# A change to a kernel

A Trainium2 kernel in Tile. Each change is traced through the code before it is run; then its result is given, and at the end why.

## The inputs

From the reference program:

~~~python
D_MODEL = 1024
BATCH = 1
SEQ = 2048
DEPTH = 1
DEC_BATCH = 1
DEC_SEQ = 512
PAST_LEN = 128
GRID_W = 64
D_MIX = D_MODEL
N_MIXERS = 4
GROUP_W = D_MIX // N_MIXERS
HEAD_DIM = 64
GROUP_HEADS = GROUP_W // HEAD_DIM
EPS = 1e-6
SGU_CHUNK = 128
DN_HEADS = GROUP_HEADS
DN_DK = HEAD_DIM
DN_DV = HEAD_DIM
DN_CHUNK = 64
CONV_K = 5
DN_CONV_CH = DN_HEADS * (2 * DN_DK + DN_DV)
ATT_HEADS = GROUP_HEADS
ATT_KV_HEADS = 2
ATT_QBLOCK = 128
ROPE_THETA = 10000.0
ROPE_AXIS_DIM = HEAD_DIM // 2
ROPE_FREQS = ROPE_AXIS_DIM // 2
POOL_WINDOWS = (2, 4, 8, 16)
POOL_GROUP = GROUP_W // len(POOL_WINDOWS)
IN_WIDTHS = (
    GROUP_W, GROUP_W, GROUP_W,
    DN_HEADS * DN_DK, DN_HEADS * DN_DK, DN_HEADS * DN_DV,
    DN_HEADS * DN_DV, 2 * DN_HEADS, 2 * DN_HEADS,
    ATT_HEADS * HEAD_DIM, ATT_KV_HEADS * HEAD_DIM,
    ATT_KV_HEADS * HEAD_DIM, ATT_HEADS * HEAD_DIM,
    GROUP_W, GROUP_W,
)
IN_COLS = sum(IN_WIDTHS)
kernel_name = "hybrid_parallel_group_encoder"
~~~

The reference program's inputs, by name, type and shape:

~~~text
x_prompt: float32 [1, 2048, 1024]
x_sample: float32 [1, 512, 1024]
norm_w: float32 [1, 1024]
w_in: float32 [1, 1024, 3088]
sgu_w: float32 [1, 4, 128, 128]
sgu_b: float32 [1, 4, 128]
conv_w: float32 [1, 5, 768]
a_log: float32 [1, 2, 4]
dt_bias: float32 [1, 2, 4]
dn_norm_w: float32 [1, 64]
q_norm_w: float32 [1, 64]
k_norm_w: float32 [1, 64]
pool_w: float32 [1, 4, 64, 64]
pool_scale: float32 [1, 256]
w_out: float32 [1, 1024, 1024]
~~~

## The kernel

This version passes the check below. Parts that the changes do not touch are left out, as marked.

~~~python
from contextlib import ExitStack
import concourse.bass as bass
import concourse.tile as tile
from concourse import mybir
from concourse._compat import with_exitstack
F32 = mybir.dt.float32
F16 = mybir.dt.float16
I32 = mybir.dt.int32
AF = mybir.ActivationFunctionType
ALU = mybir.AluOpType
AX = mybir.AxisListType
PSUM = bass.MemoryType.PSUM
DRAM = bass.MemoryType.DRAM
WS = 256.0
IWS = 1.0 / WS
MS = 1.0 / 16.0
EPS = 1e-6
KSC = 16.0
SSC = 8.0
DSC = 16.0
EARLY = 4
NAA = 5
LAG = 4
KBV = 1
E8 = 4
CVA = 0
REST = 28
PST = 1
LOWER = -2000000
NBB = 0
PAIR = ""
ZT = "tmp"
RT = "tmp"
MID = 3
URG = 4000000
MAGIC = float(0x5F3759DF)
PASS = (("C", "D", "E", "cz1", "cz0"), ("QA", "QB", "az0", "au0", "bz1"), ("dz1", "dz0", "bz0", "az1", "au1"))
class Trunk:
    BANKS = dict(A=("a0", "a1"), B=("b0", "b1"), C=("c",), CE=("c", "e"), D=("d0", "d1"), E=("e",),
                 S=("a0", "a1", "b1"), O=("b0",), M=("c", "d1", "d0"), X=("e",), P=("a0", "a1", "e"),
                 AA=("a0", "a1", "d0"), F=("a0", "a1"), NA=("a0", "a1"), B0=("b0", "b1", "c", "e"), S0=("a0", "a1"), M0=("c", "b1"), X0=("e",),
                 M2=("c", "d1"), X1=("e", "d0"), X2=("e", "d0", "a0", "a1", "b1", "c"), S2=("a0", "a1", "b1"))
    def __init__(self, tc, NP, NS, ins, outs):
        self.tc, self.nc = tc, tc.nc
        self.I, self.O = ins, outs
        self.turn, self.pools = {}, []
        self.NP, self.NS = NP, NS
        self.T = NP + NS
        self.NB, self.NT = self.T // 512, self.T // 128
        self.seqs = [(0, NP), (NP, NS)]
        self.first = {s // 512 for s, n in self.seqs}
        self.last = {(s + n) // 512 - 1 for s, n in self.seqs}
    def rsqrt_pool(self, pool, y, x, shape, tag):
        G, V = self.nc.gpsimd, self.nc.vector
        t = pool.tile(shape, F32, tag=tag + "_t", name=tag + "_t", bufs=2)
        V.tensor_scalar(y.bitcast(I32), x.bitcast(I32), -0.5, MAGIC, op0=ALU.mult, op1=ALU.add)
        for _ in range(3):
            G.tensor_tensor(t, y, y, op=ALU.mult)
            G.tensor_tensor(t, t, x, op=ALU.mult)
            G.tensor_scalar(t, t, -0.5, 1.5, op0=ALU.mult, op1=ALU.add)
            G.tensor_tensor(y, t, y, op=ALU.mult)
    def rsqrt(self, pool, y, x, shape, tag):
        V = self.nc.vector
        t = pool.tile(shape, F32, tag=tag + "_t", name=tag + "_t", bufs=2)
        V.tensor_scalar(y.bitcast(I32), x.bitcast(I32), -0.5, MAGIC, op0=ALU.mult, op1=ALU.add)
        for _ in range(3):
            V.tensor_tensor(t, y, y, op=ALU.mult)
            V.scalar_tensor_tensor(t, t, -0.5, x, op0=ALU.mult, op1=ALU.mult)
            last = V.scalar_tensor_tensor(y, t, 1.5, y, op0=ALU.add, op1=ALU.mult)
        return last.ins
    def pool(self, ctx, name, bufs=1, side="left"):
        p = ctx.enter_context(self.tc.tile_pool(name=name, bufs=bufs, side=side, reuse_waits="tile"))
        self.pools.append((name, p))
        return p
    def split3(self, parts, x, V=None):
        V = V or self.nc.vector
        for i, p in enumerate(parts):
            V.tensor_copy(p, x)
            if i < 2:
                V.tensor_tensor(x, x, p, op=ALU.subtract)
    def bank(self, tag, shape, name):
        g = self.BANKS[tag]
        self.turn[tag] = self.turn.get(tag, -1) + 1
        return self.ps.tile(shape, F32, tag=g[self.turn[tag] % len(g)], name=name, bufs=1)
    def split_w(self, pool, src, cols, tag, stage=None):
        nc = self.nc
        t = pool.tile([128, 2, 8, cols], F16, tag=tag, name=tag)
        for c in range(0, cols, 128):
            n = min(128, cols - c)
            w = self.stage() if stage is None else stage
            nc.sync.dma_start(w[:, :, :n], src[:, c:c + n].rearrange("(k p) c -> p k c", p=128))
            self.split_w_sb(t[:, :, :, c:c + n], w[:, :, :n])
        return t
    def stage(self):
        return self.st.tile([128, 8, 128], F32, tag="wst", name="wst")
    def split_w_sb(self, t, w):
        nc = self.nc
        nc.scalar.activation(t[:, 0], w, AF.Copy, scale=WS)
        nc.vector.scalar_tensor_tensor(t[:, 1], w, WS, t[:, 0], op0=ALU.mult, op1=ALU.subtract)
    def mm_fm(self, ps, w, x):
        *_, last = self.mm_parts(ps, w, x)
        return last
    def mm_parts(self, ps, w, x):
        for k in range(8):
            for i, (a, b) in enumerate(((0, 0), (1, 0), (0, 1))):
                xk = x[k][:, b, :] if isinstance(x, list) else x[:, b, k, :]
                mm = self.nc.tensor.matmul(ps, w[:, a, k, :], xk, start=k + i == 0, stop=k == 7 and i == 2)
            yield mm.ins
    def mm_fm2(self, ps, w, x, mid=None):
        for k in range(8):
            for p, v in zip(ps, w):
                for i, (a, b) in enumerate(((0, 0), (1, 0), (0, 1))):
                    mm = self.nc.tensor.matmul(p, v[:, a, k, :], x[k][:, b, :], start=k + i == 0, stop=k == 7 and i == 2)
            if mid and k == MID:
                mid(mm.ins)
        return mm.ins
    def consts(self, ctx):
        tc, nc, I = self.tc, self.nc, self.I
        self.cp = cp = self.pool(ctx, "const")
        self.nw = cp.tile([128, 8], F32, name="nw")
        self.ident = cp.tile([128, 128], F32, name="ident")
        self.ps = ctx.enter_context(tc.tile_pool(name="psum", bufs=1, space=PSUM))
        self.dram = ctx.enter_context(tc.tile_pool(name="dram", bufs=1, space=DRAM))
        NB, NT = self.NB, self.NT
        d = self.dram
        self.XS = [d.tile([128, 2, 8, 512], F16, name=f"xs{b}") for b in range(NB)]
        self.KX = [d.tile([4, 3, 64, 4, 2, 128], F16, name=f"kx{b}") for b in range(NB)]
        self.KV = [d.tile([4, 128, 512], F32, name=f"kv{b}") for b in range(NB)]
        self.MIX = [[d.tile([128, 2, 512], F16, name=f"mix{b}_{f}") for f in range(8)] for b in range(NB)]
        self.DG = [d.tile([128, 1024], F32, name=f"dg{b}") for b in range(NB)]
        self.XL = [d.tile([128, 1024], F32, name=f"xl{b}") for b in range(NB)]
        self.OD = [d.tile([128, 4, 256], F32, name=f"od{b}") for b in range(NB)]
        self.AT = [[d.tile([128, 2, 512], F16, name=f"at{t}_{i}") for i in range(2)] for t in range(NT)]
        self.SZ = [[d.tile([128, 512], F32, name=f"sz{b}_{f}") for f in range(4)] for b in range(NB)]
        self.QS = [d.tile([2, 4, 64, 512], F16, name=f"qs{b}") for b in range(NB)]
        self.KS = [d.tile([2, 2, 64, 512], F16, name=f"ks{b}") for b in range(NB)]
        self.TT = [[d.tile([128, 2, 512], F16, name=f"tt{t}_{i}") for i in range(2)] for t in range(NT)]
        self.DIF = [[d.tile([128, 512], F32, name=f"dif{b}_{f}") for f in range(2)] for b in range(NB)]
        self.MXD = [[d.tile([128, 512], F32, name=f"mxd{b}_{f}") for f in range(2)] for b in range(NB)]
        self.VT = [d.tile([128, 4, 260], F16, name=f"vt{b}") for b in range(NB)]
        self.LCJ = cp.tile([128, NT, 8], F32, name="lcj")
        self.C16 = cp.tile([128, NT, 3, 8], F16, name="c16")
        self.EG = [cp.tile([128, NT, 4], F32, name=f"eg{i}") for i in range(2)]
        self.NEG = [cp.tile([128, NT, 4], F32, name=f"neg{i}") for i in range(2)]
        self.KDS = [cp.tile([128, NT, 4], F32, name=f"kds{i}") for i in range(2)]
        self.EGT = cp.tile([128, NT, 8], F32, name="egt")
        self.RQK = cp.tile([128, NT, 8], F32, name="rqk")
    def load(self, name, shape, src=None, pool=None):
        t = (pool or self.cp).tile(shape, F32, tag=name, name=name)
        self.nc.sync.dma_start(t, self.I[name] if src is None else src)
        return t
    def late_consts(self, p):
        nc, I, cp = self.nc, self.I, self.cp
# ... lines 154 to 159 left out
        for i, n in enumerate(("negf", "negb")):
            t = cp.tile([128, 128], F16, tag=n + "h", name=n)
            nc.gpsimd.dma_start(t, I[n])
            self.neg.append(t)
        self.id16 = cp.tile([128, 128], F16, name="id16")
        nc.vector.tensor_copy(self.id16, self.ident)
        self.dnw = cp.tile([128, 1], F32, name="dnw")
# ... lines 167 to 169 left out
        self.sel = cp.tile([24, 8], F16, name="sel")
        nc.gpsimd.dma_start(self.sel, I["sel"])
    def phase1(self):
        tc, nc, I = self.tc, self.nc, self.I
        V, A, G, PE = nc.vector, nc.scalar, nc.gpsimd, nc.tensor
        NB = self.NB
        with ExitStack() as ctx:
            P = lambda n, b: self.pool(ctx, n, b, "right")
            xp, ho, sp, rp = P("x1", 5), P("h1o", 1), P("s1", 2), P("raw", 2)
            wp, he, ep, gp = P("w1", 1), P("h1e", 1), P("e1", 2), P("gt", 1)
            W, C = {}, {}
            def get_w(c, stage=None):
                if c not in W:
                    if c == "tm":
                        W[c] = self.split_w(wp, I["wtm"], 400, "wtm")
                    else:
                        W[c] = self.split_w(wp, I["wg1"][:, c * 128:(c + 1) * 128], 128, f"w1_{c}", stage)
                return W[c]
            def sgu_consts():
                C["w"] = sgu = gp.tile([128, 4, 128], F32, name="sgu")
                nc.sync.dma_start(sgu, I["sguT"])
                C["b"] = sgb = gp.tile([128, 2, 128], F32, name="sgb")
                for h in range(4):
                    nc.sync.dma_start(sgb[(h % 2) * 64:(h % 2) * 64 + 64, h // 2, :],
                                      I["sgu_b"][h:h + 1, :].to_broadcast([64, 128]))
            raws, sums = {}, {}
            def row_sums(b):
                ss = sums[b] = sp.tile([128, 4], F32, tag="ssx", name="ssx")
                for tt in range(4):
                    t0 = b * 512 + tt * 128
                    xm = sp.tile([128, 1024], F32, tag="xm", name="xm")
                    nc.sync.dma_start(xm, I["x"][t0:t0 + 128, :])
                    A.activation(xm, xm, AF.Square, accum_out=ss[:, tt:tt + 1])
            def load_x(b):
                xt = []
                def load_xt(k):
                    if b == 0 and k > 4:
                        xk = ep.tile([128, 512], F32, tag="cv", name="xt") if k < 7 else \
                            ep.tile([128, 512], F32, tag="sq", name="xt", bufs=1)
                    else:
                        xk = xp.tile([128, 512], F32, tag="xt", name="xt")
                    nc.sync.dma_start(xk, I["xT"][k * 128:(k + 1) * 128, b * 512:(b + 1) * 512])
                    xt.append(xk)
                if b == 0:
                    r0 = rp.tile([128, 6, 516], F32, tag="raw", name="sq0")
                    x0 = rp.tile([128, 6, 516], F32, tag="raw", name="sq1")
# ... lines 216 to 232 left out
                    ss = sp.tile([128, 4], F32, tag="ss0", name="ss0")
# ... lines 234 to 241 left out
                r = sp.tile([128, 4], F32, tag="rx", name="rx")
# ... lines 243 to 247 left out
                xs = (ho if b % 2 else he).tile([128, 2, 8, 512], F16, tag="xs", name="xs")
# ... lines 249 to 257 left out
            def conv(b):
# ... lines 259 to 261 left out
                for ct in range(6):
                    cv = ep.tile([128, 512], F32, tag="cv", name="cv")
# ... lines 264 to 270 left out
                    if ct < 4:
                        s, pair = 1 - ct // 2, ct % 2
                        dst = cv if s else ep.tile([128, 512], F32, tag=f"k{pair}", name="k", bufs=1)
# ... lines 274 to 276 left out
                        hl = ep.tile([128, 2, 512], F16, tag="hl", name="hl")
# ... lines 278 to 286 left out
                        sq = ep.tile([128, 512], F32, tag="sq", name="sq", bufs=1)
# ... lines 288 to 291 left out
                    else:
                        v = ep.tile([128, 512], F32, tag=f"v{ct}", name="v", bufs=1)
                        C["silu"] = A.activation(v, cv, AF.Silu).ins
                        vs.append(v)
                x8 = ep.tile([128, 4, 8], F32, tag="x8", name="x8")
                V.tensor_scalar(x8[:, :, 4:8], sq_ps, EPS, None, op0=ALU.add)
                kv = ep.tile([128, 4, 2, 4, 64], F32, tag="kv", name="kv", bufs=1)
                heads = lambda x: x.rearrange("p (a b) d -> p a b d", a=2)
                turned = lambda x: x.rearrange("p b a d -> p a b d")
                def turn(t2, parts):
                    tp = self.bank("B", [128, 2, 2, 2, 64], "tp")
                    for i in range(2):
                        for pr in range(2):
                            tt = 2 * t2 + i
                            PE.transpose(tp[:, i, pr].rearrange("p a d -> p (a d)"),
                                         parts[pr][:, tt * 128:(tt + 1) * 128], self.ident)
                    return tp
                for t2 in range(2):
                    tp = turn(t2, keys)
                    sq = ep.tile([128, 2, 4, 64], F32, tag="sq", name="sqk", bufs=1)
# ... lines 312 to 320 left out
                vsc = ep.tile([128, 4, 4], F32, tag="vsc", name="vsc")
# ... lines 322 to 330 left out
            def qkv(b, xs):
                raw = rp.tile([128, 6, 516], F32, tag="raw", name="raw")
# ... lines 333 to 346 left out
            def tmajor(b, xs):
                w = get_w("tm")
                av = ep.tile([128, 4, 256], F32, tag="av", name="av", bufs=1)
                vt = ep.tile([128, 4, 2, 130], F16, tag="vt", name="vt", bufs=1)
# ... lines 351 to 368 left out
                sq = sp.tile([128, 16, 64], F32, tag="xm", name="sqa")
                A.activation(sq.rearrange("p a d -> p (a d)"), av.rearrange("p a d -> p (a d)"), AF.Square)
                s4 = sp.tile([128, 16], F32, tag="s4", name="s4")
                V.tensor_reduce(s4, sq, axis=AX.X, op=ALU.add)
                V.tensor_scalar(s4, s4, 1.0 / 64.0, EPS, op0=ALU.mult, op1=ALU.add)
                r4 = ep.tile([128, 16], F32, tag="r4", name="r4")
# ... lines 375 to 378 left out
            def sgu_mix(b, av):
                for ft in range(2):
                    mx = self.bank("D", [128, 4, 128], "mx")
                    for tt in range(4):
                        for hh in range(2):
                            h = 2 * ft + hh
                            PE.matmul(mx[hh * 64:(hh + 1) * 64, tt, :], av[:, tt, h * 64:(h + 1) * 64],
                                      C["w"][:, h, :], start=True, stop=True)
                    t1 = ep.tile([128, 4, 128], F32, tag="sq", name="t1", bufs=1)
                    V.tensor_tensor(t1, mx, C["b"][:, ft:ft + 1, :].to_broadcast([128, 4, 128]), op=ALU.add)
                    nc.sync.dma_start(self.MXD[b][ft], t1.rearrange("p t i -> p (t i)"))
            self.BA = gp.tile([128, self.NT, 16], F32, name="ba")
            self.ones = gp.tile([128, 128], F32, name="ones")
# ... lines 392 to 394 left out
            early = ho.tile([128, 2, 8, 512], F16, tag="xs", name="early").bitcast(F32).rearrange(
# ... lines 396 to 416 left out
    def gates(self, p):
        tc, nc, I = self.tc, self.nc, self.I
        V, A, G, PE = nc.vector, nc.scalar, nc.gpsimd, nc.tensor
        n, ts = self.NT, slice(0, self.NT)
        sh = [128, n, 8]
        be, al = self.BA[:, ts, 0:8], self.BA[:, ts, 8:16]
        T = lambda name, shape: p.tile(shape, F32, tag=name, name=name)
        dt = T("dt", [128, 8])
        nc.sync.dma_start(dt, I["dt_bias"].rearrange("(o c) -> o c", o=1).to_broadcast([128, 8]))
        na = T("na", [128, 8])
        nc.sync.dma_start(na, I["a_log"].rearrange("(o c) -> o c", o=1).to_broadcast([128, 8]))
        A.activation(na, na, AF.Exp)
        b = T("b", sh)
        V.tensor_scalar(b, be, -80.0, -1.0, op0=ALU.max, op1=ALU.mult)
        A.activation(b, b, AF.Exp)
        V.tensor_scalar(b, b, 1.0, None, op0=ALU.add)
        V.reciprocal(b, b)
        xa, e, u, l = (T(name, sh) for name in ("xa", "e", "u", "l"))
        bc = lambda t: t.unsqueeze(1).to_broadcast(sh)
        V.tensor_tensor(xa, al, bc(dt), op=ALU.add)
        V.scalar_tensor_tensor(e, xa, -1.0, xa, op0=ALU.mult, op1=ALU.min)
        A.activation(e, e, AF.Exp)
        V.tensor_scalar(u, e, 1.0, None, op0=ALU.add)
        A.activation(l, u, AF.Ln)
        V.scalar_tensor_tensor(u, u, -1.0, e, op0=ALU.add, op1=ALU.subtract)
        V.tensor_tensor(l, l, u, op=ALU.subtract)
        V.scalar_tensor_tensor(l, xa, 0.0, l, op0=ALU.max, op1=ALU.add)
        g = l
        V.scalar_tensor_tensor(g, l, -1.0, bc(na), op0=ALU.mult, op1=ALU.mult)
        rk = self.RQK[:, ts, 0:4]
        rk2 = T("rk2", [128, n, 4])
        V.tensor_tensor(rk2, rk, rk, op=ALU.mult)
        lams = b
        V.tensor_tensor(lams.rearrange("p t (i h) -> p t i h", i=2), b.rearrange("p t (i h) -> p t i h", i=2),
                        rk2.unsqueeze(2).to_broadcast([128, n, 2, 4]), op=ALU.mult)
        lcj = self.LCJ[:, ts]
        V.tensor_scalar(lcj, lams, 1e-37, None, op0=ALU.max)
        ln = A.activation(lcj, lcj, AF.Ln).ins
        with tc.issue_after(ln):
            for i in range(2):
                lam = lams[:, :, i * 4:i * 4 + 4]
                for m, dst in ((self.mg[i], self.EG[i]), (self.lg[i], self.KDS[i])):
                    q = self.bank("D", [128, n, 4], "gq")
                    PE.matmul(q, m, g[:, :, i * 4:i * 4 + 4], start=True, stop=True)
                    A.activation(dst[:, ts], q, AF.Exp)
                q = self.bank("D", [128, n, 4], "gc")
                PE.matmul(q, self.mc[i], g[:, :, i * 4:i * 4 + 4], start=True, stop=True)
                V.tensor_tensor(lcj[:, :, i * 4:i * 4 + 4], lcj[:, :, i * 4:i * 4 + 4], q, op=ALU.subtract)
                c = T("c", [128, n, 4])
                V.tensor_copy(c, q)
                self.split3([self.C16[:, ts, k, i * 4:i * 4 + 4] for k in range(3)], c)
                V.tensor_scalar(self.EG[i][:, ts], self.EG[i][:, ts], 1.0 / (KSC * SSC), None, op0=ALU.mult)
                V.tensor_scalar(self.NEG[i][:, ts], self.EG[i][:, ts], -1.0, None, op0=ALU.mult)
                V.scalar_tensor_tensor(self.KDS[i][:, ts], self.KDS[i][:, ts], DSC, lam, op0=ALU.mult, op1=ALU.mult)
            q = self.bank("D", [128, n, 8], "gtot")
            PE.matmul(q.rearrange("p t c -> p (t c)"), self.ones, g.rearrange("p t c -> p (t c)"), start=True, stop=True)
            A.activation(self.EGT[:, ts], q, AF.Exp)
    SRC = ("bz0", "bz1", "QA", "QB", "C", "D", "cz0", "cz1", "dz0", "dz1", "au0", "au1", "az0", "az1")
    def fold(self):
        nc, I, G, PE, A = self.nc, self.I, self.nc.gpsimd, self.nc.tensor, self.nc.scalar
        self.late = []
        self.W2, self.folded, self.nw2 = {}, {}, 0
        bd = self.wp.tile([128, 2, 128], F32, name="bd")
        G.memset(bd, 0.0)
        for g in range(4):
            r = slice((g % 2) * 64, (g % 2) * 64 + 64)
            nc.sync.dma_start(bd[r, g // 2, r], I["pool_w"][g])
        self.bd = bd
    def weights(self, *names):
        nc, I, PE, A = self.nc, self.I, self.nc.tensor, self.nc.scalar
# ... lines 487 to 493 left out
        for n in names:
            self.W2[n] = self.wp.tile([128, 2, 8, 128], F16, tag=f"w2_{self.nw2 % 5}", name="w2")
# ... lines 496 to 512 left out
    def phase2(self, names, ep, shared, stop=None):
        tc, nc, I = self.tc, self.nc, self.I
        V, A, G, PE = nc.vector, nc.scalar, nc.gpsimd, nc.tensor
        NB, W = self.NB, self.W2
        if "qw" not in vars(self):
            wp = self.wp
            self.qw = qw = wp.tile([128, 4], F32, name="qw")
# ... lines 520 to 522 left out
            self.pedge = wp.tile([128, 2, 2, 8], F32, name="pedge")
            nc.sync.dma_start(self.pedge, I["pedge"])
            self.pinv = wp.tile([128, 2], F32, name="pinv")
            nc.sync.dma_start(self.pinv, I["pinv"])
            self.rexp, self.blk = [], wp.tile([128, 8], F32, name="blk")
            nc.sync.dma_start(self.blk, I["blk"])
            for h in (4, 2):
                self.rexp.append(wp.tile([3 * h, 128], F16, name=f"rexp{h}"))
                nc.gpsimd.dma_start(self.rexp[-1], I[f"rexp{h}"])
            self.psc = wp.tile([128, 2], F32, name="psc")
            nc.sync.dma_start(self.psc, I["pool_scale"].rearrange("(f p) -> p f", p=128))
        qw, pedge, pinv, rexp, blk = self.qw, self.pedge, self.pinv, self.rexp, self.blk
        def tmp(name, tag):
            return ep.tile([128, 528], F32, tag=tag, name=name, bufs=2)
        def tmp512(name, tag="tmp"):
            return tmp(name, tag)[:, 0:512]
        pools = {}, {}
        def parts(acc, n, xs):
            for ins in self.mm_parts(acc, W[n], xs):
                yield
            later(ins)
        def gate(n, xs, dst, tags, acc=None):
            if acc is None:
                acc = self.bank(tags, [128, 512], "accz")
                yield from parts(acc, n, xs)
            A.activation(dst, acc, AF.Tanh, scale=0.5 * IWS)
            V.scalar_tensor_tensor(dst, dst, 1.0, acc, op0=ALU.add, op1=ALU.mult)
        def norm_sums(sq, h):
            sb = self.bank("NA", [128, 512], "ssp")
            for tt in range(4):
                PE.matmul(sb[:, tt * h:tt * h + h], sq[:, tt * 128:tt * 128 + 128], blk[:, 0:4] if h == 4 else blk[:, 4:6],
                          start=True, stop=True)
            s = ep.tile([128, 4, h], F32, tag=f"s{h}", name="s")
            V.tensor_scalar(s.rearrange("p t h -> p (t h)"), sb[:, 0:4 * h], 1.0 / 64.0, EPS, op0=ALU.mult, op1=ALU.add)
            r = ep.tile([128, 4, h], F32, tag=f"r{h}", name="r")
            self.rsqrt_pool(ep, r, s, [128, 4, h], f"r{h}")
            r16 = ep.tile([128, 4, 3, h], F16, tag=f"r16{h}", name="r16")
            self.split3([r16[:, :, i, :] for i in range(3)], r, G)
            return r16
        def norm_turn(r16, h):
            sb = self.bank("NA", [128, 512], "turned")
            for tt in range(4):
                PE.matmul(sb[0:3 * h, tt * 128:tt * 128 + 128], r16[:, tt].rearrange("p i h -> p (i h)"), self.id16,
                          start=True, stop=True)
            rt = ep.tile([12, 512], F16, tag="rt16", name="rt16", bufs=1)
            A.activation(rt[0:3 * h], sb[0:3 * h, :], AF.Copy)
            return rt
        def norm_spread(rt, h):
            rb = self.bank("NA", [128, 512], "rb")
            PE.matmul(rb, rexp[0 if h == 4 else 1], rt[0:3 * h], start=True, stop=True)
            return rb
        def pool_block(b, f):
            x = pools[f].pop(b)
            lo, hi, every = slice(0, 64), slice(64, 128), slice(0, 128)
            def add(o, i, r, a, c, w):
                n, j = 512 + 2 * w, 8 - w
                G.tensor_tensor(o[r, j:j + n], i[r, j - a:j - a + n], i[r, j + c:j + c + n], op=ALU.add)
            sg, sh = tmp("sg", "pw"), tmp("sh", "pw")
            if f == 0:
                add(sg, x, every, 1, 0, 1)
                add(sh, sg, hi, 1, 1, 0)
            else:
                add(sg, x, every, 1, 0, 7)
                add(sh, sg, every, 1, 1, 6)
                add(sg, sh, every, 2, 2, 4)
                add(sh, sg, hi, 4, 4, 0)
            for r, y in ((lo, sg), (hi, sh)):
                if b in self.first:
                    G.tensor_tensor(y[r, 8:16], y[r, 8:16], pedge[r, f, 0, :], op=ALU.mult)
                if b in self.last:
                    G.tensor_tensor(y[r, 512:520], y[r, 512:520], pedge[r, f, 1, :], op=ALU.mult)
                V.scalar_tensor_tensor(sg[r, 8:520], y[r, 8:520], pinv[r, f:f + 1], x[r, 8:520],
                                       op0=ALU.mult, op1=ALU.subtract)
            nc.sync.dma_start(self.DIF[b][f], sg[:, 8:520])
        def new_raw(b, f):
            raw = pools[f][b] = ep.tile([128, 528], F32, tag=f"raw{f}", name="rawp")
            return raw
        def pool_ready(b, f):
            raw = pools[f][b]
            if b in self.first:
                G.memset(raw[:, 0:8], 0.0)
            else:
                before = pools[f][b - 1]
                G.tensor_copy(raw[:, 0:8], before[:, 512:520])
                G.tensor_copy(before[:, 520:528], raw[:, 8:16])
                pool_block(b - 1, f)
            if b in self.last:
                G.memset(raw[:, 520:528], 0.0)
                pool_block(b, f)
        def store_qk(dst, s):
            if s.shape[2] == 2:
                for half in range(2):
                    for hl in range(2):
                        nc.sync.dma_start(dst[hl, :, half * 32:half * 32 + 32, :], s[:, hl, half, :])
            else:
                for half in range(2):
                    for hl in range(2):
                        nc.sync.dma_start(dst[hl, :, half * 32:half * 32 + 32, :], s[half * 64:half * 64 + 64, hl, 0, :])
        def rope_q(a, c, cs):
            t = [tmp512("rt", RT) for _ in range(2)]
            V.tensor_tensor(t[0], a, cs[:, 1], op=ALU.mult)
            V.tensor_tensor(t[1], c, cs[:, 1], op=ALU.mult)
            V.tensor_tensor(a, a, cs[:, 0], op=ALU.mult)
            V.tensor_tensor(c, c, cs[:, 0], op=ALU.mult)
            V.tensor_tensor(a, a, t[1], op=ALU.subtract)
            V.tensor_tensor(c, c, t[0], op=ALU.add)
        def finish_q(b, q, rt):
            s = ep.tile([128, 2, 2, 512], F16, tag="qk16", name="q16", bufs=1)
            with urgent():
                rb = norm_spread(rt, 4)
                for i in range(2):
                    V.tensor_tensor(q[i], q[i], rb, op=ALU.mult)
            for i in range(2):
                A.activation(s[:, 0, i], q[i], AF.Copy)
                V.tensor_tensor(s[:, 1, i], q[i], s[:, 0, i], op=ALU.subtract)
            store_qk(self.QS[b], s)
        def rope_k(kt, ks, cs):
            V.scalar_tensor_tensor(kt, kt, qw[:, 2:3], cs[:, 0], op0=ALU.mult, op1=ALU.mult)
            V.scalar_tensor_tensor(ks, ks, qw[:, 3:4], cs[:, 1], op0=ALU.mult, op1=ALU.mult)
            G.tensor_tensor(kt, kt, ks, op=ALU.add)
        def finish_k(b, kt, rt):
            s = ep.tile([128, 2, 2, 512], F16, tag="qk16", name="k16", bufs=1)[:, :, 0:1]
            with urgent():
                rb = norm_spread(rt, 2)
                V.tensor_tensor(kt, kt, rb, op=ALU.mult)
            A.activation(s[:, 0, 0], kt, AF.Copy)
            G.tensor_tensor(s[:, 1, 0], kt, s[:, 0, 0], op=ALU.subtract)
            store_qk(self.KS[b], s)
        def later(ins):
            if late:
                with tc.issue_after(ins):
                    late.pop(0)()
        urgent = lambda: tc.high_priority(offset=URG)
        late = self.late
        def load_xs(b):
            xs = []
            for k in range(8):
                x = self.xp.tile([128, 2, 512], F16, tag="xs2", name="xs2", bufs=8)
                nc.sync.dma_start(x, self.XS[b][:, :, k, :])
                xs.append(x)
            return xs
        def gates(b, xs=None):
            tags = tags_of(b)
            xs = xs or load_xs(b)
            for n in names:
                if n[0] in "bc":
                    z = tmp512("zz", ZT)
                    yield from gate(n, xs, z, tags)
                    nc.sync.dma_start(self.SZ[b]["bc".index(n[0]) * 2 + int(n[2])], z)
                    continue
                if n[:2] not in ("az", "dz"):
                    continue
                ft = int(n[2])
                ld = tmp512("ld")
                nc.sync.dma_start(ld, (self.MXD if n[0] == "a" else self.DIF)[b][ft])
                z = tmp512("gz", "pw")
                yield from gate(n, xs, z, tags)
                if n[0] == "a":
                    acc = self.bank(tags, [128, 512], "accu")
                    yield from parts(acc, f"au{ft}", xs)
                    V.tensor_tensor(ld, ld, acc, op=ALU.mult)
                    G.tensor_tensor(ld, ld, z, op=ALU.mult)
                    self.store_mix(ep, b, ft, ld, 2.0 ** -17, shared)
                else:
                    V.scalar_tensor_tensor(z, ld, self.psc[:, ft:ft + 1], z, op0=ALU.mult, op1=ALU.mult)
                    self.store_mix(ep, b, 6 + ft, z, 2.0 ** -9, shared)
        def tags_of(b):
            if not shared:
                return ("A", "A", "X0", "X0", "X0")[b]
            return "AA" if names is PASS[0] and b < NAA else "A"
        def chain(sq, h, finish):
            st = {}
            def first():
                with urgent():
                    st["r"] = norm_sums(sq, h)
            def turn():
                with urgent():
                    st["r"] = norm_turn(st["r"], h)
            late.extend([first, turn, lambda: finish(st["r"])])
        for b in range(NB if stop is None else stop):
# ... lines 703 to 709 left out
            def col(n):
                acc = self.bank(tags, [128, 512], "accq")
                return acc, self.mm_fm(acc, W[n], xs)
            if "QA" in names or "C" in names:
                t0 = b * 512 - (0 if b * 512 < self.NP else self.NP)
                cs = ep.tile([128, 2, 512], F32, tag="cs", name="cs", bufs=1)
                nc.sync.dma_start(cs, I["rope"][:, :, t0:t0 + 512])
            if "QA" in names:
                q = [ep.tile([128, 512], F32, tag=f"q{i}", name="q", bufs=1) for i in range(2)]
                sqs = []
                for i, n in enumerate(("QA", "QB")):
                    acc, mm = col(n)
                    sqs.append(tmp512("sq"))
                    A.activation(sqs[i], acc, AF.Square, scale=IWS)
                    A.activation(q[i], acc, AF.Copy, scale=qw[:, i:i + 1])
                    later(mm)
                G.tensor_tensor(sqs[0], sqs[0], sqs[1], op=ALU.add)
                rope_q(q[0], q[1], cs)
                chain(sqs[0], 4, lambda r, a=(b, q): finish_q(*a, r))
            if "E" in names:
                acc, mm = col("E")
                raw = new_raw(b, 1)
                A.activation(raw[:, 8:520], acc, AF.Copy, scale=IWS)
                later(mm)
                pool_ready(b, 1)
            if "C" in names:
                kt, ks = [ep.tile([128, 512], F32, tag=f"k{i}", name="k", bufs=1) for i in range(2)]
                raw = new_raw(b, 0)
                ac, ad = (self.bank(tags, [128, 512], "accq") for _ in range(2))
                mm = self.mm_fm2((ac, ad), (W["C"], W["D"]), xs, later)
                A.activation(kt[lo], ac[lo], AF.Copy, scale=IWS)
                A.activation(ks[hi], ac[lo], AF.Copy, scale=IWS)
                A.activation(raw[lo, 8:520], ac[hi], AF.Copy, scale=IWS)
                A.activation(kt[hi], ad[lo], AF.Copy, scale=IWS)
                A.activation(ks[lo], ad[lo], AF.Copy, scale=IWS)
                A.activation(raw[hi, 8:520], ad[hi], AF.Copy, scale=IWS)
                sqk = tmp512("sqk")
                A.activation(sqk, kt, AF.Square)
                rope_k(kt, ks, cs)
                later(mm)
                chain(sqk, 2, lambda r, a=(b, kt): finish_k(*a, r))
                pool_ready(b, 0)
            for _ in gates(b, xs):
                pass
        while late and names is not PASS[0]:
            late.pop(0)()
        return gates
    def phase3(self, kp, ap, wp, ep, e5, rest, post):
        tc, nc, I = self.tc, self.nc, self.I
        V, A, G, PE, NB = nc.vector, nc.scalar, nc.gpsimd, nc.tensor, self.NB
        if True:
            wo = []
            for k in range(8):
                t = wp.tile([128, 2, 1024], F16, name=f"wo{k}")
                w = self.stage().rearrange("p a b -> p (a b)")
                nc.sync.dma_start(w, I["w_out"][k * 128:k * 128 + 128, :])
                A.activation(t[:, 0], w, AF.Copy, scale=WS)
                V.scalar_tensor_tensor(t[:, 1], w, WS, t[:, 0], op0=ALU.mult, op1=ALU.subtract)
                wo.append(t)
            def w0(b):
                return "0" if b == 0 else "2" if b == self.NB - 1 else ""
            def load_q(b, h):
                qa = ap.tile([128, 512], F16, tag="qa", name="qa")
                qb = ap.tile([65, 512], F16, tag="qb", name="qb")
                for i in range(2):
                    nc.sync.dma_start(qa[i * 64:i * 64 + 64, :], self.QS[b][0, h])
                nc.sync.dma_start(qb[0:64, :], self.QS[b][1, h])
                return qa, qb
            def row_max(seq, b, h):
# ... lines 779 to 782 left out
                mm = ap.tile([128, 4, nsc], F32, tag="mm", name="mm")
# ... lines 784 to 790 left out
                m16 = ap.tile([128, 4], F16, tag="m16", name="m16")
# ... lines 792 to 798 left out
            def attn(seq, b, h, nxt):
                s0, n, KA, KB, vt = seq
                nst, kv = n // 128, h // 2
                if h == 0:
                    ocs[b] = ap.tile([128, 4, 4, 64], F32, tag="oc", name="oc")
                oc = ocs[b]
                qa, qb = qs.pop((b, h))
                O = self.bank("O", [128, 4, 65], "O")
                for st in range(nst):
                    c = slice(st * 128, st * 128 + 128)
                    sp = self.bank("S" + w0(b), [128, 512], "sp")
                    PE.matmul(sp, KA[kv][:, c], qa, start=True, stop=False)
                    PE.matmul(sp, KB[kv][:, c], qb, start=False, stop=True)
                    e = ap.tile([128, 512], F32, tag="e", name="e", bufs=4)
                    A.activation(e, sp, AF.Exp)
                    next(nxt, None)
                    p = ap.tile([128, 2, 512], F16, tag="p", name="p", bufs=6)
# ... lines 816 to 824 left out
                rd = ap.tile([128, 4, 1], F32, tag="rd", name="rd")
# ... lines 826 to 831 left out
                for f in range(2):
                    sz = ap.tile([128, 512], F32, tag="sz3", name="sz3", bufs=1)
# ... lines 834 to 840 left out
            def outproj(b):
                mix = []
                for f in range(8):
                    p, tag, n = (pool5(), "mx5", 7) if b % 2 and f < 7 else (ep, "mx4", 1) if b % 2 else (ep, "mx3", 8)
                    m = p.tile([128, 2, 512], F16, tag=tag, name="mx3", bufs=n)
                    nc.sync.dma_start(m, self.MIX[b][f])
                    mix.append(m)
                def units():
                    for tt in range(4):
                        t0 = b * 512 + tt * 128
                        xr = ep.tile([128, 1024], F32, tag="xr", name="xr")
                        nc.sync.dma_start(xr, I["x"][t0:t0 + 128, :])
                        y = ep.tile([128, 1024], F32, tag="y", name="y")
# ... lines 854 to 870 left out
            def pool5():
                if not p5:
                    p5.append(e5())
                return p5[0]
            def pump(ins):
                clock[0] += 1
                n = 1
                with tc.high_priority(offset=LOWER), tc.issue_after(ins):
                    while n and queue and queue[0][0] <= clock[0]:
                        if next(queue[0][1], 0) == 0:
                            queue.pop(0)
                        else:
                            n -= 1
            def load_kv(s0, n):
                KA, KB = [], []
                vt = kp.tile([128, n // 512, 4, 2, 130], F16, tag=f"vt{s0}", name="vt3")
                for b in range(n // 512):
                    nc.sync.dma_start(vt[:, b].rearrange("p t k d -> p t (k d)"), self.VT[s0 // 512 + b])
                for kv in range(2):
                    ka = kp.tile([128, n], F16, tag=f"ka{s0}{kv}", name="ka")
                    kb = kp.tile([65, n], F16, tag=f"kb{s0}{kv}", name="kb")
# ... lines 892 to 950 left out
                def rest():
                    for b in range(self.NB - PST, self.NB):
                        yield from gates(b)
                    c2.close()
                self.phase3(kp, ap, wp, e3, lambda: self.pool(c1, "e5"), rest(), lambda b: post(po, b))
    def front(self, dp, dq):
        nc = self.nc
        V, A, G, PE = nc.vector, nc.scalar, nc.gpsimd, nc.tensor
        TTs = [dp.tile([128, 8, 128], F32, name=f"tt{d}") for d in range(2)]
        Tns = [dp.tile([128, 8, 64], F32, name=f"tn{d}") for d in range(2)]
        for x in TTs + Tns:
            G.memset(x, 0.0)
        done, st = [], {}
        def pre(t):
            grp = "B" if done else "B0"
            kx, ky = [dq.tile([128, 4, 2, 128], F16, tag=f"kx{i}", name="kx", bufs=2) for i in range(2)]
# ... lines 967 to 969 left out
            if t % 4 == 0:
# ... lines 971 to 974 left out
                st["ct"] = dq.tile([24, 512], F16, tag="ct", name="ct", bufs=1)
# ... lines 976 to 978 left out
            for d in range(2):
# ... lines 980 to 982 left out
                dt = dq.tile([128, 4, 128], F32, tag="dt", name="dt", bufs=3)
# ... lines 984 to 989 left out
            for d in range(2):
                nls.append(dp.tile([128, 4, 128], F32, tag="nl", name="nl", bufs=8 + 2 * EARLY))
# ... lines 992 to 1003 left out
            for d in range(2):
                nl = nls[d]
                dg = dq.tile([128, 4, 32], F32, tag="dg", name="dg", bufs=2)
# ... lines 1007 to 1014 left out
                at = dq.tile([128, 2, 512], F16, tag="at16", name="at16", bufs=2)
# ... lines 1016 to 1019 left out
        def lanes(tds):
            L = len(tds) * 16
            b = tds[0][0] // 4
            done.append(b)
            nf = dp.tile([128, 1056], F32, tag="lnl", name="lnl", bufs=1)
            xf = dp.tile([128, 1056], F32, tag="lx", name="lx", bufs=1)
            sq = lambda t: t[:, 0:1024].rearrange("p (a b) -> p a b", b=32)
            halves = lambda t: t.rearrange("p (h x) -> p h x", x=528)[:, :, 0:512].rearrange(
                "p h (a b) -> p h a b", b=32)[:, :, :, 0:16]
            nl, xt, nh, xh = sq(nf), sq(xf), halves(nf), halves(xf)
# ... lines 1030 to 1032 left out
            def dot(out, x, y, shape):
                tmp = dp.tile([128, 1024], F32, tag="ltmp", name="ltmp", bufs=1)
                n = shape[1] * shape[2] * shape[3]
                t = tmp[:, 0:n].rearrange("p (a b c) -> p a b c", a=shape[1], b=shape[2])
                V.tensor_tensor(t, x.to_broadcast(shape), y.to_broadcast(shape), op=ALU.mult)
                V.tensor_reduce(out, t, axis=AX.X, op=ALU.add)
# ... lines 1039 to 1047 left out
        def levels(t):
            nls = [[st.pop((t + j, d)) for j in range(2)] for d in range(2)]
            at = lambda d, j, rows, cols: nls[d][j // 4][rows, j % 4, cols]
            both = range(2)
            tnds = []
            for d in both:
                TT, Tn = TTs[d], Tns[d]
                d32 = dp.tile([128, 8, 32], F32, tag=f"d32{d}", name="d32", bufs=1)
# ... lines 1056 to 1059 left out
                if d == 0:
                    tnd = dp.tile([128, 8, 32], F32, tag="tnd", name="tnd", bufs=1)
# ... lines 1062 to 1070 left out
                for j in range(2):
                    B = 2 * d + j
# ... lines 1073 to 1081 left out
            z1 = dp.tile([128, 8, 64], F32, tag="z", name="z1", bufs=2)[:, :, 0:32]
            for u in range(8):
                for d, H, pr, sr in halves:
                    PE.matmul(z1p[sr, u, :], at(d, u, pr, sr), tnds[d][pr, u, :], start=True, stop=True,
                              tile_position=(pr.start, sr.start))
            A.activation(z1, z1p, AF.Copy)
            t1p = self.bank("CE", [128, 8, 32], "t1p")
            tnp = self.bank("CE", [128, 8, 32], "tnp")
            for u in range(8):
                for d, H, pr, sr in halves:
                    PE.matmul(t1p[pr, u, :], z1[sr, u, :], TTs[d][sr, u, sr], start=True, stop=True,
                              tile_position=(sr.start, pr.start))
                for d, H, pr, sr in halves:
                    if H == d:
                        PE.matmul(tnp[sr, u, :], TTs[d][sr, u, sr], z1[sr, u, :], start=True, stop=True,
                                  tile_position=(sr.start, sr.start))
            for d, H, pr, sr in halves:
# ... lines 1099 to 1105 left out
            z2 = dp.tile([128, 8, 64], F32, tag="z", name="z2", bufs=2)
            for u in range(8):
                for d, Pr, Sr in ends:
                    PE.matmul(z2p[Sr, u, :], at(d, u, Pr, Sr), Tns[d][Pr, u, :], start=True, stop=True,
                              tile_position=(Pr.start, Sr.start))
            A.activation(z2, z2p, AF.Copy)
            t2p = self.bank("CE", [128, 8, 64], "t2p")
            for u in range(8):
                for d, Pr, Sr in ends:
                    PE.matmul(t2p[Pr, u, :], z2[Sr, u, :], TTs[d][Sr, u, Sr], start=True, stop=True,
                              tile_position=(Sr.start, Pr.start))
            for d, Pr, Sr in ends:
                TT = TTs[d]
                A.activation(TT[Pr, :, Sr], t2p[Pr], AF.Copy)
                t16 = dp.tile([128, 2, 8, 128], F16, tag="tt16", name="tt16", bufs=1)
# ... lines 1121 to 1125 left out
    def recurrence(self, dp):
        nc = self.nc
        V, A, G, PE = nc.vector, nc.scalar, nc.gpsimd, nc.tensor
        S = {}
        done = {}
        def rec(t, d, seq):
            b, tt = t // 4, t % 4
            kx = dp.tile([128, 4, 2, 128], F16, tag="kx3", name="kx3", bufs=2)
            nc.sync.dma_start(kx.rearrange("p h s f -> p (h s f)"),
                              self.KX[b][tt, 0:2].rearrange("p d h s f -> (p d) (h s f)"))
            kv = dp.tile([128, 2, 4, 64], F32, tag="kv2", name="kv2", bufs=2)
            nc.sync.dma_start(kv.rearrange("p s h d -> p (s h d)"), self.KV[b][tt])
            at, TT = [dp.tile([128, 2, 4, 128], F16, tag=n, name=n, bufs=2) for n in ("at2", "tt2")]
# ... lines 1139 to 1141 left out
            k16 = dp.tile([128, 2, 4, 2, 64], F16, tag="kd16", name="kd16", bufs=2)
# ... lines 1143 to 1147 left out
            up = self.bank("D", [128, 512], "up")
            ks = up.rearrange("p (q h d) -> p q h d", q=2, h=4)
            o = dp.tile([128, 4, 64], F32, tag="o", name="o", bufs=3)
            PAIRS = ((0, 0), (0, 1), (1, 0))
            each = lambda x: x.unsqueeze(2).to_broadcast([128, 4, 64])
            if s is None:
                S[seq, d] = dp.tile([128, 4, 64], F32, tag=f"S{seq}{d}", name="S", bufs=1)
            if s is not None:
                s16 = dp.tile([128, 2, 4, 64], F16, tag=f"s16{d}", name="s16", bufs=1)
                A.activation(s16[:, 0], s, AF.Copy, scale=SSC)
                V.scalar_tensor_tensor(s16[:, 1], s, SSC, s16[:, 0], op0=ALU.mult, op1=ALU.subtract)
                for q in range(2):
                    for h in range(4):
                        for i in range(2):
                            PE.matmul(ks[:, q, h, :], kx[:, h, q, :], s16[:, i, h, :], start=i == 0, stop=i == 1)
                V.tensor_tensor(o, ks[:, 0], each(self.NEG[d][:, t, :]), op=ALU.mult)
                V.tensor_tensor(kv[:, 1], o, kv[:, 1], op=ALU.add)
                V.tensor_tensor(o, ks[:, 1], each(self.EG[d][:, t, :]), op=ALU.mult)
                G.tensor_tensor(s, s, each(self.EGT[:, t, d * 4:d * 4 + 4]), op=ALU.mult)
            r = kv[:, 1]
            r16, v16 = [dp.tile([128, 2, 4, 64], F16, tag=n, name=n, bufs=2) for n in ("r16", "v16")]
            A.activation(r16[:, 0], r, AF.Copy, scale=DSC)
            V.scalar_tensor_tensor(r16[:, 1], r, DSC, r16[:, 0], op0=ALU.mult, op1=ALU.subtract)
            av, su = ks[:, 0], ks[:, 1]
            for h in range(4):
                for n, (a, c) in enumerate(PAIRS):
# ... lines 1174 to 1191 left out
            if second:
                ol = dp.tile([128, 4, 64], F32, tag="ol", name="ol", bufs=1)
# ... lines 1194 to 1198 left out
        def post(dp, b):
            ob = dp.tile([128, 4, 4, 64], F32, tag="ob", name="ob", bufs=1)
            nc.sync.dma_start(ob.rearrange("p t h d -> p t (h d)"), self.OD[b])
            m = dp.tile([128, 4, 4], F32, tag="om", name="om", bufs=2)
            for i in range(2):
                sq = dp.tile([128, 8, 64], F32, tag="szb", name="osq", bufs=1)
# ... lines 1205 to 1208 left out
            V.tensor_tensor(m, m, rq, op=ALU.mult)
            V.tensor_scalar(m, m, 1.0 / 64.0, EPS, op0=ALU.mult, op1=ALU.add)
            s = dp.tile([128, 4, 4], F32, tag="os", name="os", bufs=2)
            self.rsqrt(dp, s, m, [128, 4, 4], "os")
# ... lines 1213 to 1215 left out
            for f in range(2):
                sz = dp.tile([128, 512], F32, tag="szb", name="szb", bufs=1)
# ... lines 1218 to 1228 left out
        step, post = self.recurrence(rp)
# ... lines 1230 to 1260 left out
    def store_mix(self, pool, b, f, y, scale, shared=False):
        nc = self.nc
        if shared:
            m = pool.tile([128, 2, 2, 512], F16, tag="qk16", name="mixs", bufs=1)[:, 0]
        else:
            m = pool.tile([128, 2, 512], F16, tag="mixs", name="mixs", bufs=1)
        nc.scalar.activation(m[:, 0], y, AF.Copy, scale=scale * MS)
        nc.vector.scalar_tensor_tensor(m[:, 1], y, scale * MS, m[:, 0], op0=ALU.mult, op1=ALU.subtract)
        nc.sync.dma_start(self.MIX[b][f], m)
def host_arrays(np, inp):
    g = {k: np.asarray(v) for k, v in inp.items()}
    xp, xs = g["x_prompt"][0], g["x_sample"][0]
    NP, NS = xp.shape[0], xs.shape[0]
# ... lines 1274 to 1310 left out
    k0, k1 = (wcol(kn, i)[:64] for i in range(2))
# ... lines 1312 to 1323 left out
    out["rexp4"] = np.tile(blk[:, 0:4].T, (3, 1))
    out["rexp2"] = np.tile(blk[:, 4:6].T, (3, 1))
    out["sel"] = np.tile(np.eye(8, dtype=f4), (3, 1))
# ... lines 1327 to 1330 left out
    ang = np.tile(ang.reshape(32, n), (4, 1))
# ... lines 1332 to 1334 left out
def kernel(**inputs):
# ... lines 1336 to 1342 left out
    ins = {k: nc.dram_tensor("in_" + k, a.shape, _mybir.dt.from_np(a.dtype), kind="ExternalInput").ap()
           for k, a in arrays.items()}
    outs = [nc.dram_tensor(n, (s, 1024), F32, kind="ExternalOutput").ap() for n, s in (("y_prompt", NP), ("y_sample", NS))]
# ... lines 1346 to 1350 left out
~~~

## The check

Each version is built for the chip and then run in the instruction-level simulator with its race detector on. The run must end, and the outputs must be finite and agree with the reference within bounds. A version can fail by a data race, a semaphore race, a deadlock, NaN or inf, wrong values, a read of memory that it has not written, or a refusal by the build. The simulator fills memory that was never written with NaN and refuses most reads of bytes that still belong to an earlier tile. Tile gives a tile its slot at its first write; tiles of one tag take their slots in the order in which the code first writes them, while other ready work may be reordered; a deadlock over slots is found when the kernel is built.

## Change 1, to the kernel above

~~~diff
--- before.py
+++ after.py
@@ -553,7 +553,8 @@
                 PE.matmul(sb[:, tt * h:tt * h + h], sq[:, tt * 128:tt * 128 + 128], blk[:, 0:4] if h == 4 else blk[:, 4:6],
                           start=True, stop=True)
             s = ep.tile([128, 4, h], F32, tag=f"s{h}", name="s")
-            V.tensor_scalar(s.rearrange("p t h -> p (t h)"), sb[:, 0:4 * h], 1.0 / 64.0, EPS, op0=ALU.mult, op1=ALU.add)
+            A.activation(s.rearrange("p t h -> p (t h)"), sb[:, 0:4 * h], AF.Copy, scale=1.0 / 64.0)
+            G.tensor_scalar(s, s, EPS, None, op0=ALU.add)
             r = ep.tile([128, 4, h], F32, tag=f"r{h}", name="r")
             self.rsqrt_pool(ep, r, s, [128, 4, h], f"r{h}")
             r16 = ep.tile([128, 4, 3, h], F16, tag=f"r16{h}", name="r16")
@@ -570,7 +571,9 @@
         def norm_spread(rt, h):
             rb = self.bank("NA", [128, 512], "rb")
             PE.matmul(rb, rexp[0 if h == 4 else 1], rt[0:3 * h], start=True, stop=True)
-            return rb
+            rs = ep.tile([128, 512], F32, tag="rs", name="rs", bufs=1)
+            A.activation(rs, rb, AF.Copy)
+            return rs
         def pool_block(b, f):
             x = pools[f].pop(b)
             lo, hi, every = slice(0, 64), slice(64, 128), slice(0, 128)
@@ -650,8 +653,9 @@
             store_qk(self.KS[b], s)
         def later(ins):
             if late:
+                step = late.pop(0)
                 with tc.issue_after(ins):
-                    late.pop(0)()
+                    step and step()
         urgent = lambda: tc.high_priority(offset=URG)
         late = self.late
         def load_xs(b):
@@ -698,7 +702,7 @@
             def turn():
                 with urgent():
                     st["r"] = norm_turn(st["r"], h)
-            late.extend([first, turn, lambda: finish(st["r"])])
+            late.extend([first, None, turn, lambda: finish(st["r"])])
         for b in range(NB if stop is None else stop):
             if not shared:
                 for _ in gates(b):
@@ -752,7 +756,8 @@
             for _ in gates(b, xs):
                 pass
         while late and names is not PASS[0]:
-            late.pop(0)()
+            step = late.pop(0)
+            step and step()
         return gates
     def phase3(self, kp, ap, wp, ep, e5, rest, post):
         tc, nc, I = self.tc, self.nc, self.I
@@ -1079,7 +1084,7 @@
                     p, s = (2 * H, 2 * H + 1) if d == 0 else (2 * H + 1, 2 * H)
                     halves.append((d, H, slice(p * 32, p * 32 + 32), slice(s * 32, s * 32 + 32)))
             z1p = self.bank("CE", [128, 8, 32], "z1p")
-            z1 = dp.tile([128, 8, 64], F32, tag="z", name="z1", bufs=2)[:, :, 0:32]
+            z1 = dp.tile([128, 8, 32], F32, tag="z1", name="z1", bufs=1)
             for u in range(8):
                 for d, H, pr, sr in halves:
                     PE.matmul(z1p[sr, u, :], at(d, u, pr, sr), tnds[d][pr, u, :], start=True, stop=True,
@@ -1103,7 +1108,7 @@
                 A.activation(TTs[d][pr, :, sr], t1p[pr], AF.Copy)
             ends = [(d, slice(d * 64, d * 64 + 64), slice(64 - d * 64, 128 - d * 64)) for d in both]
             z2p = self.bank("CE", [128, 8, 64], "z2p")
-            z2 = dp.tile([128, 8, 64], F32, tag="z", name="z2", bufs=2)
+            z2 = dp.tile([128, 8, 64], F32, tag="z2", name="z2", bufs=1)
             for u in range(8):
                 for d, Pr, Sr in ends:
                     PE.matmul(z2p[Sr, u, :], at(d, u, Pr, Sr), Tns[d][Pr, u, :], start=True, stop=True,
@@ -1147,7 +1152,7 @@
             s = S.get((seq, d))
             up = self.bank("D", [128, 512], "up")
             ks = up.rearrange("p (q h d) -> p q h d", q=2, h=4)
-            o = dp.tile([128, 4, 64], F32, tag="o", name="o", bufs=3)
+            o = dp.tile([128, 4, 64], F32, tag="o", name="o", bufs=2)
             PAIRS = ((0, 0), (0, 1), (1, 0))
             each = lambda x: x.unsqueeze(2).to_broadcast([128, 4, 64])
             if s is None:
~~~

### Trace

1. The diff, hunk by hunk.
 - norm_sums: the VectorE read of bank `sb` becomes a ScalarE Copy with scale 1/64 into `s`, then a GpSimd add of EPS in place on `s` (tag `s{h}`).
 - norm_spread: new tile `rs`, [128, 512] F32, tag "rs", bufs=1 in `ep`. ScalarE copies `rb` into it, and `rs` is returned.
 - later: pops `step` first and calls it only if it is not None.
 - chain: four entries, `[first, None, turn, finish]`, where there were three.
 - the closing drain of phase2: skips None.
 - levels: `z1` gets tag "z1", [128, 8, 32], and `z2` gets tag "z2", each bufs=1.
 - rec: `o` goes from bufs=3 to 2.

2. norm_sums operands. `sb[:, 0:4 * h]` is [128, 4h], and the rearranged `s` has the same shape. The PE matmuls write columns `tt * h:tt * h + h` for tt 0..3, so for h=4 columns 0..15 and for h=2 columns 0..7 are written before the read. GpSimd touches only `s`, which is in SBUF; the Trainium skill's PSUM page says GpSimd cannot reach PSUM, and here it does not. The value is x/64 + EPS as before. Tile orders the ScalarE write, the GpSimd update and the read in `rsqrt_pool` through `s`. This place closes.

3. norm_spread operands. `rb` is written whole by one matmul, then copied whole to `rs`. finish_q reads all of `rs` twice on VectorE. finish_k multiplies `kt`, also [128, 512], by it. With bufs=1 the next `rs` waits for those reads. No unwritten byte is read. The name `rb` in the callers now means the SBUF tile.

4. Space. `rs` adds 512*4 = 2048 bytes per partition. Tag "z" had 2*8*64*4 = 4096 bytes; now 8*32*4 + 8*64*4 = 1024 + 2048 = 3072, which saves 1024. `o` loses one buffer of 4*64*4 = 1024. The net is 0 if the pools live together; the lines of run that would show it are left out, so no total can be formed.

5. z1 and z2. `z1` is written by `A.activation(z1, z1p, AF.Copy)` over [128, 8, 32] and read by the t1p and tnp matmuls as `z1[sr, u, :]`, 32 columns. A second call of levels waits for those matmuls, which are earlier in code and do not need the later `z1`. `z2` behaves the same way. For `o`, each rec call takes one tile. Some lines of rec are left out, but two slots leave one call's tile alive beside the next one's. Nothing printed forms a cycle.

6. The chain now takes one more call of later. Question: does finish still come before its inputs' slots are wanted again? In pass 0, `names` is ("C", "D", "E", "cz1", "cz0"). The calls per block, in code order, are: E once; `mid` inside mm_fm2 at k == MID = 3; once after rope_k; then the chain is extended; then cz1 and cz0 through parts.
 - Before: cz1 ran first, cz0 ran turn, and E of the next block ran finish, ahead of `ac` and `ad`.
 - After: cz1 runs first, cz0 pops None, E of the next block runs turn, and `mid` of the next block runs finish.
 
 So finish_k(b-1) is now emitted in the middle of the C/D matmuls of block b. In code it still precedes the first writes of the new `kt` and `ks`, which are `A.activation(kt[lo], ac[lo], ...)` and those after it. Data order alone is therefore right.

7. Banks at that point. finish_k calls norm_spread, whose `rb` comes from "NA" = ("a0", "a1"). `ac` and `ad` come from `tags`, which is "AA" = ("a0", "a1", "d0") for pass 0 while b < NAA = 5. The rows are 2048 + 512 = 2560, so NB = 5, which agrees with the five entries in tags_of. Each block takes five AA turns: E, ac, ad, cz1, cz0. Counting from turn 0:
 - b=0: E a0, ac a1, ad d0, cz1 a0, cz0 a1.
 - b=1: E d0, ac a0, ad a1, cz1 d0, cz0 a0.
 - b=2: E a1, ac d0, ad a0.
 - b=3: E a0, ac a1, ad d0.
 - b=4: E d0, ac a0, ad a1.
 
 In block 1 `ac` and `ad` hold both a0 and a1. Both had their first write at k=0, ahead of `rb` in code order, and each bank tag has bufs=1.

8. Can `rb` of finish_k(0) get a bank in block 1? Whichever of a0 and a1 the NA turn picks, its holder must be released first.
 - `ac` is released after `A.activation(kt[lo], ac[lo])`, `ks[hi]` and `raw[lo]`; `ad` after `kt[hi]`, `ks[lo]` and `raw[hi]`.
 - The new `kt` has tag "k0", bufs=1, so its first write needs the slot of `kt` of block 0.
 - That slot is freed only after all accessors of the old `kt`, among them `V.tensor_tensor(kt, kt, rb, op=ALU.mult)` in finish_k(0) and the Copy and subtract after it.
 - That multiply needs `rs`, which needs `rb`.
 
 For a0: rb waits for ac, ac for the new kt, the new kt for the old kt, the old kt for the multiply, and the multiply for rb. For a1: `ad` is read into `kt[hi]`, the same new tile, so the cycle is the same.

9. Could reordering or another turn offset open it? `urgent()` changes priority only, and no ready instruction lies on the cycle. If AA started at another turn, the ac/ad pairs would still go through (a1, d0), (a0, a1), (d0, a0) in successive blocks, and blocks 1 to 4 cover all three. Some block therefore holds both NA banks while finish of the block before is pending. An unseen extra entry in `late` could shift the pops, but fold sets `self.late = []` and only chain is printed to extend it.

10. Pass 1, briefly. After the chain there are three calls: az0, au0 and bz1, which take first, None and turn. finish_q(b) therefore falls to the call after QA of block b+1, after `A.activation(q[0], acc, ...)` already wants tag "q0", bufs=1. There the new `q[0]` waits for finish_q(b), and `acc` of QA is held meanwhile. If NA's turn names that bank, the same kind of cycle closes. This comes after pass 0 and depends on the turn.

11. Weighing. The arithmetic, operand and tag changes close. The spare entry in chain moves finish_k behind the claim of `ac` and `ad`, and in block 1 of pass 0 a cycle over bank a0 or a1 and slot "k0" stands on every schedule. Slot deadlocks are found when the kernel is built, so that is the failure expected first, ahead of any value being computed.

Verdict before the run: it deadlocks (chance of passing: 5 in 100).

### Result

The version deadlocked.

~~~text
DeadlockException: Deadlock detected!
Tile wst_11080 (needed by I-11081, InstDMACopy from kernel.py::511) is waiting for a slot of tag 'wst' (without tag= or offset=, a tile's tag is its name) of pool 'wst' (bufs=2); all of that tag's slots are held by wst_11070, wst_11075.
Tile w2_11069 (needed by I-11072, InstActivation from kernel.py::98) is waiting for a slot of tag 'w2_0' of pool 'w2' (bufs=1); all of that tag's slots are held by w2_1433.
Tile w2_11074 (needed by I-11077, InstActivation from kernel.py::98) is waiting for a slot of tag 'w2_1' of pool 'w2' (bufs=1); all of that tag's slots are held by w2_1452.
Tile kx3_5656 (needed by I-5657, InstDMACopy from kernel.py::1139) is waiting for a slot of tag 'kx3' (without tag= or offset=, a tile's tag is its name) of pool 'dr' (bufs=2); all of that tag's slots are held by kx3_5492, kx3_5574.
Tile kv2_5658 (needed by I-5659, InstDMACopy from kernel.py::1142) is waiting for a slot of tag 'kv2' (without tag= or offset=, a tile's tag is its name) of pool 'dr' (bufs=2); all of that tag's slots are held by kv2_5494, kv2_5576.
Tile xs2_3754 (needed by I-3755, InstDMACopy from kernel.py::665) is waiting for a slot of tag 'xs2' (without tag= or offset=, a tile's tag is its name) of pool 'x2' (bufs=8); all of that tag's slots are held by xs2_3515, xs2_3517, xs2_3519, xs2_3521, xs2_3523, xs2_3525, xs2_3527, xs2_3529.
Tile cs_3770 (needed by I-3771, InstDMACopy from kernel.py::720) is waiting for a slot of tag 'cs' (without tag= or offset=, a tile's tag is its name) of pool 'e2' (bufs=1); all of that tag's slots are held by cs_3531.
Tile rb_3610 (needed by I-3611, InstMatmult from kernel.py::573) is waiting for a slot of tag 'a0' of pool 'psum' (bufs=1); all of that tag's slots are held by accq_3583.
Tile k_3580 (needed by I-3645, InstActivation from kernel.py::744) is waiting for a slot of tag 'k0' of pool 'e2' (bufs=1); all of that tag's slots are held by k_3363.
[cut]
~~~

## Trying a fix

Step 8 found it: rb_3610 wants bank a0, held by accq_3583; that holder's reader writes k_3580, which wants k0 from k_3363, awaiting rb_3610. Step 10 warns of q0. Repair must finish each chain by its third call, keeping None; joining turn and finish serves both passes.

~~~diff
--- before.py
+++ after.py
@@ -703,5 +703,6 @@
                 with urgent():
                     st["r"] = norm_turn(st["r"], h)
-            late.extend([first, None, turn, lambda: finish(st["r"])])
+                finish(st["r"])
+            late.extend([first, None, turn])
         for b in range(NB if stop is None else stop):
             if not shared:
~~~

finish_k now comes at E, before ac and ad claim banks and before the new kt; finish_q comes at bz1, before the next q tiles. Both calls are where they stood before the change. The new risk is that one call claims both NA banks, but their holders are read without needing finish. rs, the z1 and z2 slots and two o slots show no cycle; left-out lines and a space total remain a modest doubt. Chance of passing: 86 in 100.

The patched version passed the check.

The run confirms that joining `turn` and `finish`, with `None` kept, ends the deadlock: the version builds and passes the simulator's check. It was not run on a chip. The patch cures the fault and gives up the `later` call that separated turn from finish. "Repair must finish each chain by its third call" is too strong: a free slot for the new `kt` would also cut the wait, so the `k` and `q` slot counts are another place to mend. No run tested the q0 case alone.

## Why change 1 failed

The deciding rule comes from bufs=1 and the message: a slot stays held until its tile's last use. A step that frees a slot must therefore not wait for a bank whose reader writes the next tile into that same slot.

Before the change the chain had three entries, so `finish_k` was issued at E, before `ac` was claimed. For the last block of pass 0 it came at QA of pass 1, where no new `kt` follows. The patched version restores both places.

On a chip. The build stops while the instructions are being ordered, so no program exists and nothing reaches a chip.

The trace in hindsight. Steps 6 to 8 decided it and hold: the shifted pop, the banks of `ac` and `ad`, and the cycle through "k0". The recounts hold: turns 5 and 20 of AA give E on d0 and `ac` on a0 in blocks 1 and 4; the 2048 bytes of `rs` equal the 1024 freed from z and the 1024 freed from `o`, which cancel only if the pools live together, as step 4 says. The message names no block, so block 1 rests on AA starting at turn 0, which step 9 allowed for. Step 5 on `o` and step 9 on `late` rested partly on left-out lines. Step 10's second cycle, on "q0", is not in the printed part of the message, which is cut; the patched version removes that wait as well, since `finish_q` is issued at bz1, before the next `q` tiles.

To carry over. When a change delays a queued step, list which banks and tag slots the code now claims before that step's new place, and check whether the step needs a bank that is freed only through a slot the step itself must release.
